# A change to a kernel

A Trainium2 kernel in raw Bass for eight cores. Each change is traced through the code before it is run; then its result is given, and at the end why.

## The inputs

From the reference program:

~~~python
D_MODEL = 1024
BATCH = 1
SEQ = 2048
DEPTH = 1
D_MIX = D_MODEL
D_CONV = D_MIX // 2
CONV_KERNEL = 31
D_GLA_V = D_MIX - D_CONV
D_GLA_K = D_GLA_V // 2
GLA_HEADS = 4
HEAD_K = D_GLA_K // GLA_HEADS
HEAD_V = D_GLA_V // GLA_HEADS
GATE_RANK = 16
GATE_TAU = 16.0
CHUNK = 64
D_FF = ((8 * D_MODEL + 3 * 256 - 1) // (3 * 256)) * 256
D_IN = 2 * D_CONV + 2 * D_GLA_K + 2 * D_GLA_V + GATE_RANK
EPS = 1e-6
kernel_name = "hybrid_conv_gla_adaln_block"
_drawn_inputs = setup_inputs
def setup_inputs(seed: int = 0) -> dict:
    key = jax.random.key(seed)
    ks = jax.random.split(key, 20)
    f32 = jnp.float32
    def nrm(k, shape, scale):
        return jax.random.normal(k, shape, f32) * scale
    return {
        "x": nrm(ks[0], (BATCH, SEQ, D_MODEL), 1.0),
        "c": nrm(ks[1], (BATCH, D_MODEL), 1.0),
        "w_ada": nrm(ks[2], (DEPTH, D_MODEL, 6 * D_MODEL), D_MODEL ** -0.5),
        "b_ada": nrm(ks[3], (DEPTH, 6 * D_MODEL), 0.02),
        "g_mix": 1.0 + nrm(ks[4], (DEPTH, D_MODEL), 0.02),
        "w_in": nrm(ks[5], (DEPTH, D_MODEL, D_IN), D_MODEL ** -0.5),
        "conv_w": nrm(ks[6], (DEPTH, CONV_KERNEL, D_CONV), CONV_KERNEL ** -0.5),
        "conv_b": nrm(ks[7], (DEPTH, D_CONV), 0.02),
        "ln_g": 1.0 + nrm(ks[8], (DEPTH, D_CONV), 0.02),
        "ln_b": nrm(ks[9], (DEPTH, D_CONV), 0.02),
        "w_a2": nrm(ks[10], (DEPTH, GATE_RANK, D_GLA_K), GATE_RANK ** -0.5),
        "b_a2": nrm(ks[11], (DEPTH, D_GLA_K), 0.02),
        "gla_norm_g": 1.0 + nrm(ks[12], (DEPTH, HEAD_V), 0.02),
        "w_out": nrm(ks[13], (DEPTH, D_MIX, D_MODEL), D_MIX ** -0.5),
        "g_ffn": 1.0 + nrm(ks[14], (DEPTH, D_MODEL), 0.02),
        "w_ffn_in": nrm(ks[15], (DEPTH, D_MODEL, 2 * D_FF), D_MODEL ** -0.5),
        "w_ffn_out": nrm(ks[16], (DEPTH, D_FF, D_MODEL), D_FF ** -0.5),
        "w_ada_final": nrm(ks[17], (D_MODEL, 2 * D_MODEL), D_MODEL ** -0.5),
        "b_ada_final": nrm(ks[18], (2 * D_MODEL,), 0.02),
        "g_final": 1.0 + nrm(ks[19], (D_MODEL,), 0.02),
    }
def setup_inputs(seed=0):
    import zlib
    import numpy as np
    out = dict(_drawn_inputs(seed))
    spreads = {}
    factors = {'g_mix': 4.868,
     'conv_b': 48.919,
     'ln_g': 64.0,
     'ln_b': 64.0,
     'b_a2': 8.0,
     'gla_norm_g': 8.0,
     'g_ffn': 15.584,
     'g_final': 9.499,
     'b_ada_final': 3.147}
    for name, (base, spread) in spreads.items():
        noise = np.random.default_rng([zlib.crc32(name.encode()), seed]).standard_normal(out[name].shape)
        drawn = base * np.exp(spread * noise) if base else spread * noise
        out[name] = __import__('jax').numpy.asarray(drawn.astype(out[name].dtype))
    for name, factor in factors.items():
        out[name] = (out[name] * factor).astype(out[name].dtype)
    return out
~~~

## The kernel

This version passes the check below. Parts that the changes do not touch are left out, as marked.

~~~python
from contextlib import ExitStack
import numpy as np
import concourse.bass as bass
from concourse import mybir
ALU = mybir.AluOpType
ACT = mybir.ActivationFunctionType
F32 = mybir.dt.float32
F32R = mybir.dt.float32r
U8 = mybir.dt.uint8
CORES = 8
P = 128
EPS = 1e-6
GATE_TAU = 16.0
C = 128
LEVELS = [64, 32, 16, 8, 4, 2, 1]
T, D = 2048, 1024
OWN = T // CORES
NCH = OWN // C
TAPS, DC = 31, 512
HALO = TAPS - 1
TH = HALO + OWN
KD = D // P
CT = DC // P
RANK, DK = 16, 256
KT = DK // P
HV, DV = 512, 128
HEADS = HV // DV
# ... lines 28 to 30 left out
PT = (T - OWN) // P
KA = RANK + DK
A = KT * NCH
W = 1024
# ... lines 35 to 39 left out
L = range(len(LEVELS))
# ... lines 41 to 44 left out
FIRST = (["a", "k0", "k1", "q0", "q1"] + [f"{s}{j}" for j in range(CT) for s in ("cg", "cv")]
         + [f"v{i}" for i in range(4)])
EARLIER = [n for i in range(PT + 1) for n in [f"xt{i}"] * (i < PT) + [f"xn{i - 1}"] * (i > 0)]
GATES = [f"og{j}" for j in range(CT)]
WOUT = [f"wo{k}" for k in range(KD)]
FFN = [f"{s}{f}" for f in range(FT) for s in ("ga", "up", "dn")]
STREAM = FIRST + EARLIER + GATES + WOUT + FFN
# ... lines 52 to 64 left out
BESIDE_TILE = {2: [("sc2", 6)], 3: [("sc2", 7)]} | {i: [("gt1", i - 4)] for i in range(4, 4 + KD - GT1_LATE)}
BESIDE_OUT = [("gt1", k) for k in range(KD - GT1_LATE, KD)]
BESIDE_FFN = {m * 6 + j: [(LATE[3 + m], 2 * j), (LATE[3 + m], 2 * j + 1)] for m in range(3) for j in range(KD // 2)}
FREED = ([(n + AHEAD + RAW, s) for n in sorted(BESIDE_OWN) for s in BESIDE_OWN[n]]
         + [(PLACE[f"xn{i}"] + RAW, s) for i in sorted(BESIDE_TILE) for s in BESIDE_TILE[i]]
# ... lines 70 to 79 stand in the diff
    NCOL += _n
class Line:
    def __init__(self, sem, names):
        self.sem, self.names, self.next = sem, list(names), 0
        self.at = {n: i + 1 for i, n in enumerate(self.names)}
    def done(self, instruction, name):
        assert self.names[self.next] == name, (self.names[self.next], name)
        self.next = (self.next + 1) % len(self.names)
        instruction.then_inc(self.sem, 1)
    def wait(self, engine, name, unit=0):
        value = unit * len(self.names) + self.at[name]
        if value > 0:
            engine.wait_ge(self.sem, value)
def build_program():
    nc = bass.Bass("TRN2", target_bir_lowering=False)
    def dram(name, shape, dtype=F32, kind="ExternalInput"):
        return nc.dram_tensor(name, shape, dtype, kind=kind).ap()
# ... lines 97 to 106 left out
    d_ada = dram("ada", [8, KD, P, D])
    d_rows = dram("rows", [5, P, D])
    d_win = dram("win", [len(FIRST) + len(GATES), P, W])
    d_xt = dram("xt", [PT, P, W])
    d_xn = dram("xn", [PT, P, W])
# ... lines 112 to 117 stand in the diff
        if name in FIRST:
            return d_win[FIRST.index(name)]
        return {"og": lambda: d_win[len(FIRST) + i], "xt": lambda: d_xt[i], "xn": lambda: d_xn[i],
                "wo": lambda: d_wout[i], "ga": lambda: d_wfi[i], "up": lambda: d_wfi[FT + i],
                "dn": lambda: d_wfo[i]}[s]()
    with ExitStack() as ctx:
        def sem(name):
            return ctx.enter_context(nc.semaphore(name))
# ... lines 126 to 128 left out
        class Region:
            end = 0
            def __init__(self, size):
                self.base = self.next = Region.end
                Region.end += (size + 63) // 64 * 64
                self.limit = Region.end
            def restart(self, at=0):
                self.next = self.base + at
                return self
            def put(self, name, shape, dtype=F32):
                size = int(np.prod(shape)) * (1 if dtype == U8 else 4)
                t = nc.alloc_sbuf_tensor_at(name, [P, *shape], dtype, offset=base + self.next)
                self.next += (size + 31) // 32 * 32
                assert self.next <= self.limit, (name, self.next, self.limit)
                return t
# ... lines 144 to 161 left out
        lo = Region(SPLIT * W * 4).put("lo", [SPLIT, W], F32R)
        r_wka = Region(KD * KA * 4)
# ... lines 164 to 174 left out
        r_xo = Region(KD * TH * 4)
        xo = r_xo.put("xo_sb", [KD, TH])
        sig = r_xo.restart().put("sig", [2, TH])
        cb = r_xo.put("cb", [KA])
        e_at = r_xo.put("e_at", [C])
        e_la = r_xo.put("e_la", [2, DK])
        e_tmp = r_xo.put("e_tmp", [DK])
        e_ksum = r_xo.put("e_ksum", [DK])
        crs = r_xo.put("crs", [OWN])
        h2t = r_xo.restart().put("h2t", [4, OWN])
# ... lines 185 to 191 stand in the diff
        sq = r_wka.restart().put("sq", [D])
        diag = r_wka.put("diag", [NCH, P])
        r_ht = Region(2 * KD * TH * 4)
        h_hi = r_ht.put("h_hi", [KD, TH], F32R)
        h_lo = r_ht.put("h_lo", [KD, TH], F32R)
# ... lines 197 to 201 left out
        r_lq = Region(28 * 1024)
        lev = r_lq.put("lev", [len(LEVELS), A * C])
        ql = r_lq.put("ql", [len(LEVELS), A, 2, C // 2])
# ... lines 205 to 210 stand in the diff
        gt1 = r_lq.put("gt1", [D])
        e_sqo = r_lq.restart(KD * HV * 4).put("e_sqo", [D])
        rows = r_lq.restart().put("rows_sb", [4, D])
        r_qd = Region(4096)
        qd = r_qd.put("qd", [A, 2, C])
# ... lines 216 to 226 left out
        st = r_sv.put("st", [NCH, HEADS, C])
# ... lines 228 to 230 left out
        sil = r_sv.restart().put("sil", [2, OWN])
        af = r_sv.put("af", [2, OWN])
        act_hi = r_sv.put("act_hi", [2, OWN], F32R)
        act_lo = r_sv.put("act_lo", [2, OWN], F32R)
        r_kn = Region(2048)
# ... lines 236 to 254 stand in the diff
        m_bank = [bank[4 + k // 2][:, k % 2 * DK:(k % 2 + 1) * DK] for k in range(KD)]
        out_bank = [[bank[4 + 2 * n + h] for h in range(2)] for n in range(NCH)]
        def vec(name, j=0):
            return vecs[:, COL[name] + j:COL[name] + j + 1]
# ... lines 259 to 269 left out
        loaded = [sem(f"loaded{s}") for s in range(RAW)]
        ada0_in = [sem(f"ada0_in{s}") for s in range(SLOTS0)]
# ... lines 272 to 282 stand in the diff
        gain_v = Line(sem("gain_v"), ["sc1", "gain1"] + [f"sh1-{b}" for b in range(KD // 2)] + ["sh_bc", "cb", "sh2", "sc2", "gain2"])
        xn_a = Line(sem("xn_a"), [f"sq{q}" for q in range(4)] + ["ln", "rstd"])
# ... lines 285 to 289 left out
        wk_v = Line(sem("wk_v"), [f"lo{k}" for k in range(KD)])
        cb_p = Line(sem("cb_p"), ["cb"])
        PROJ = [n for n in FIRST if n[0] != "v"] + [f"vn{n}" for n in range(NCH)]
        BY_V = [f"cv{j}" for j in range(CT)]
# ... lines 294 to 300 stand in the diff
        gl_v = Line(sem("gl_v"), ["min", "la"] + [f"cum{a}" for a in range(A)]
                    + [f"{s}{l}" for l in L for s in ("subq", "subk")] + ["kd"]
                    + [f"{s}{l}" for l in L for s in ("qa", "qb", "k")] + [f"pick{l}" for l in L]
                    + ["pickd0", "pickd1"])
        qd_p = Line(sem("qd_p"), ["qd"])
        ep_t, ep_z, ep_r = (sem(f"ep_{n}") for n in ("turned", "gate", "sums"))
# ... lines 307 to 309 left out
        ev_g = Line(sem("ev_g"), ["min", "la"])
        es_p = sem("es_ksum")
# ... lines 312 to 319 stand in the diff
                     + [n for m in LATE[3:] for n in [f"{m}-lo"] + [f"{m}-{h}" for h in range(2)]] + ["gf"])
        row_a = Line(sem("row_a"), LATE[3:])
        ln_p = Line(sem("ln_p"), ["mean", "v"])
        ln_v = Line(sem("ln_v"), ["c01", "c23", "sum"] + [f"d{j}" for j in range(CT)] + ["q01", "q23", "squares"]
                    + [f"{s}{j}" for s in ("n", "lo") for j in range(CT)])
        ln_a = Line(sem("ln_a"), [f"q{j}" for j in range(CT)] + ["ln", "rstd"]
# ... lines 326 to 364 left out
        def _(sp):
            def stream(name):
                n = PLACE[name]
                if n >= RAW:
                    split(sp, STREAM[n - RAW])
                sp.dma_start(raw[:, n % RAW], source(name)).then_inc(loaded[n % RAW], 16)
            def matrices(s):
                m, k = SUMS[s]
                if s >= 2:
# ... lines 374 to 379 stand in the diff
                for k in range(KD):
                    n = m * KD + k
                    if n >= SLOTS0:
                        before = f"{M01[(n - SLOTS0) // KD]}{(n - SLOTS0) % KD}"
                        m0_v.wait(sp, before)
                    sp.dma_start(ada0[:, n % SLOTS0], d_ada[m, k]).then_inc(ada0_in[n % SLOTS0], 16)
            for n in range(2):
                stream(STREAM[n])
            for to, of in ((eye[:], d_eye), (later[:], d_later[0]), (upto[:], d_later[1]), (valid[:], d_valid),
                           (a2[0:RANK + 1, :], d_a2)):
                sp.dma_start(to, of).then_inc(const_in, 16)
            stream(STREAM[2])
            xn_p.wait(sp, "ss3")
            sp.dma_start(mask_in[:], d_masks).then_inc(masks_in, 16)
            for n in range(3, RAW):
                stream(STREAM[n])
            sp.dma_start(wka[:], d_wka).then_inc(wka_in, 16)
            for s in range(2):
                matrices(s)
# ... lines 399 to 406 stand in the diff
                while following < len(SUMS) and FREED[following - 2][0] <= n:
# ... lines 408 to 410 left out
            for name, n, columns in (("0", 0, slice(0, D)), ("10", 1, half(0)), ("11", 1, half(1))):
                out_v.wait(sp, name)
                sp.dma_start(d_out[chunk(n), columns], e_out[:, n, columns]).then_inc(out_done, 16)
# ... lines 414 to 419 stand in the diff
            m0_p.wait(pool, f"sh1-{KD // 2 - 1}")
            zero_p.done(pool.memset(ql[:], 0.0), "ql")
            set_v.wait(pool, "ksum")
            for i in range(PT + LAG):
                if 1 <= i <= PT:
                    j = i - 1
                    pool.wait_ge(e_gh, i)
                    if j == 0:
                        gl_v.wait(pool, f"pick{L[-1]}")
                    if j >= 2:
                        pool.wait_ge(ep_r, j)
                    pool.tensor_tensor(la_lo[:, j % 2], e_la[:, j % 2], la_hi[:, j % 2].bitcast(F32), ALU.subtract).then_inc(ep_gl, 1)
                if i == 1:
                    gl_p.wait(pool, "diag1")
# ... lines 434 to 436 left out
                if 2 <= i:
# ... lines 438 to 441 left out
                    pool.tensor_tensor(e_ksum[:], e_ksum[:], e_dec[:, j % 2], ALU.add).then_inc(es_p, 1)
# ... lines 443 to 450 left out
        def _(act):
# ... lines 452 to 457 left out
            def earlier_rstd(i, part):
                n = PLACE[f"xn{i}"]
                if part == 0:
# ... lines 461 to 463 left out
                    elif i == 2:
                        gl_p.wait(act, f"lev{L[-1]}")
# ... lines 466 to 472 left out
            def own_first_part(k):
                gain_v.wait(act, f"sh1-{k // 2}")
# ... lines 475 to 500 left out
            def fold(k0, k1):
                for k in range(k0, k1):
                    gain_v.wait(act, "gain1")
                    act.wait_ge(wka_in, 16)
                    wk_a.done(act.activation(wk_hi[:, k], wka[:, k], ACT.Copy, scale=mods["gain1"][:, k:k + 1]), f"hi{k}")
            def own_gate():
                gl_p.wait(act, "z")
# ... lines 508 to 512 left out
            def own_queries():
                proj_a.wait(act, "q1")
                zero_p.wait(act, "qd")
# ... lines 516 to 518 left out
            def own_decays():
# ... lines 520 to 522 left out
                for a in range(A):
                    c = slice(a * C, (a + 1) * C)
                    gl_a.done(act.activation(g_kd[:, c], g_cum[:, c], ACT.Exp, scale=-1.0,
                                             bias=g_cum[:, (a + 1) * C - 1:(a + 1) * C]), f"kdec{a}")
            def own_levels(part):
                ls = slice(0, 4) if part == 0 else slice(4, len(LEVELS))
                gl_v.wait(act, f"subk{3 if part == 0 else L[-1]}")
                gl_a.done(act.activation(lev[:, ls], lev[:, ls], ACT.Exp), f"lexp{part}")
            def own_kn():
                gl_p.wait(act, "kn")
                gl_a.done(act.activation(kn[:].rearrange("p a t -> p (a t)"), bank[5][:], ACT.Copy), "kn")
            def evacuate(name):
# ... lines 535 to 548 left out
                elif name[:2] == "cg":
                    j = int(name[2])
                    if j >= 2:
                        proj_v.wait(act, f"cv{j - 2}")
                    h_v.wait(act, f"lo{KD - 1}")
                    ins = act.activation(sig[:, j % 2], b[:, 0:TH], ACT.Sigmoid)
                else:
                    ins = act.activation(vn[:, int(name[2])], b[:], ACT.Copy)
# ... lines 557 to 568 stand in the diff
                act.wait_ge(ep_z, i + 1)
# ... lines 570 to 576 left out
            def conv_norm(step):
                if step == 0:
                    for j in range(CT):
                        ln_v.wait(act, f"d{j}")
                        ln_a.done(act.activation(csq[j], conv[:, j], ACT.Square), f"q{j}")
                elif step == 1:
                    ln_p.wait(act, "v")
                    ln_a.done(act.activation(crs[:], bank[3][:, OWN:2 * OWN], ACT.Ln, scale=1.0 / DC, bias=eps[:]), "ln")
                    ln_a.wait(act, "ln")
                    ln_a.done(act.activation(crs[:], crs[:], ACT.Exp, scale=-0.5), "rstd")
                else:
                    for j in range(CT):
                        ln_v.wait(act, f"n{j}")
                        ln_a.done(act.activation(conv[:, j], conv[:, j], ACT.Silu, scale=vec("ln_g", j), bias=vec("ln_b", j)),
                                  f"y{j}")
                    for j in range(CT):
                        ln_a.wait(act, f"y{j}")
                        gl_p.wait(act, f"lev{L[-1]}")
                        ln_a.done(act.activation(yc_hi[:, j], conv[:, j], ACT.Copy), f"hi{j}")
            for part in range(2):
# ... lines 597 to 602 stand in the diff
                if 1 <= i <= PT:
# ... lines 604 to 606 left out
                if 1 <= i <= PT:
                    ev_g.wait(act, "la", j)
                    if j >= 2:
                        act.wait_ge(ep_r, j)
# ... lines 611 to 616 left out
                if i < PT:
# ... lines 618 to 621 left out
                    act.activation(e_at[0:RANK, :], bank[i % 2][0:RANK, KA:KA + C], ACT.Copy).then_inc(e_aT, 1)
                if 1 <= i <= PT:
                    act.wait_ge(ep_r, i)
# ... lines 625 to 635 left out
            def row_rstd(line, of, n, m):
# ... lines 637 to 645 left out
                line.done(act.activation(n_rstd[:, m:m + 1], n_ssq[:, 2 * m + 1:2 * m + 2], ACT.Ln, scale=1.0 / D,
                                         bias=n_rstd[:, m:m + 1]), f"ln{n}")
                line.wait(act, f"ln{n}")
                line.done(act.activation(n_rstd[:, m:m + 1], n_rstd[:, m:m + 1], ACT.Exp, scale=-0.5), f"rstd{n}")
            def own_gate_out(j):
                through(act, f"og{j}")
# ... lines 652 to 671 stand in the diff
            for i in range(4):
# ... lines 673 to 699 left out
            for f in range(FT):
# ... lines 701 to 709 left out
                if f in ROW_STEPS[::2]:
# ... lines 711 to 716 left out
                    else:
                        sum_p.wait(act, f"{LATE[LATE.index(m) - 1]}-1")
# ... lines 719 to 726 left out
        def _(dve):
# ... lines 728 to 749 left out
            for k in range(KD - 1):
                mod_step(1, k, every, f"sh1{k}", f"sh1{k - 1}" if k else None)
                if k == 3:
# ... lines 753 to 755 left out
                    gain_v.wait(dve, "sc1")
                    gain_v.done(dve.scalar_tensor_tensor(mods["gain1"][:], mods["m_sc1"][:], 1.0,
                                                         vecs[:, COL["g_mix"]:COL["g_mix"] + KD], ALU.add, ALU.mult), "gain1")
                    gain_v.wait(dve, "gain1")
                    xn_a.wait(dve, "rstd")
                    for j in range(KD):
                        xr_v.done(dve.scalar_tensor_tensor(xo[:, j], xo[:, j], mods["gain1"][:, j:j + 1], xrs[:],
                                                           ALU.mult, ALU.mult), f"xr{j}")
# ... lines 764 to 772 left out
            for k in range(KD):
                h_a.wait(dve, f"hi{k}")
                gain_v.wait(dve, f"sh1-{k // 2}")
# ... lines 776 to 792 left out
                    wk_v.done(dve.scalar_tensor_tensor(wk_lo[:, k], wka[:, k], mods["gain1"][:, k:k + 1],
                                                       wk_hi[:, k].bitcast(F32), ALU.mult, ALU.subtract), f"lo{k}")
            def shift_products():
                cb_p.wait(dve, "cb")
                h_v.wait(dve, f"lo{KD - 1}")
                gain_v.done(dve.tensor_copy(cb[:], bank[7][:, 0:KA]), "cb")
# ... lines 799 to 808 left out
            def own_subtract(l0, l1):
                if l0 == 0:
                    gl_v.wait(dve, f"cum{A - 1}")
                    cb_p.wait(dve, "cb")
# ... lines 813 to 818 left out
            def own_kd():
                gl_a.wait(dve, f"kdec{A - 1}")
                proj_a.wait(dve, "q1")
                gl_v.done(dve.tensor_tensor(g_kd[:], g_kd[:], g_k[:], ALU.mult), "kd")
            def own_levels(l0, l1):
                zero_p.wait(dve, "ql")
# ... lines 825 to 836 left out
            def own_picks(l0, l1):
                if l0 == 0:
                    zero_p.wait(dve, "st")
                for l in range(l0, l1):
                    s = LEVELS[l]
                    gl_p.wait(dve, f"lev{l}")
# ... lines 843 to 847 left out
            def own_diagonal():
                gl_v.wait(dve, f"pick{L[-1]}")
                for n in range(NCH):
                    gl_p.wait(dve, f"diag{n}")
                    gl_v.done(dve.copy_predicated(st[:, n].rearrange("p h t -> p (h t)"), masks[:, len(LEVELS) * NM:
                                                  (len(LEVELS) + 1) * NM], bank[5 + n][:]), f"pickd{n}")
            def conv_input(name):
# ... lines 855 to 857 left out
                proj_a.wait(dve, f"cg{j}")
# ... lines 859 to 899 left out
            set_v.done(dve.memset(e_at[0:RANK + 1, :], 1.0), "eaT")
# ... lines 901 to 909 stand in the diff
                            ln_v.wait(dve, "c23")
                        ln_v.done(dve.tensor_tensor(to, *of, ALU.add), name)
                elif step == 0:
                    ln_p.wait(dve, "mean")
# ... lines 914 to 925 stand in the diff
                        ln_v.done(dve.tensor_tensor(conv[:, j], conv[:, j], crs[:], ALU.mult), f"n{j}")
                else:
                    for j in range(CT):
                        ln_a.wait(dve, f"hi{j}")
                        ln_v.done(dve.tensor_tensor(yc_lo[:, j], conv[:, j], yc_hi[:, j].bitcast(F32), ALU.subtract), f"lo{j}")
            def row_sum(to, name, h, b):
# ... lines 932 to 948 stand in the diff
                gain_v.wait(dve, "sc2")
                gain_v.done(dve.scalar_tensor_tensor(mods["gain2"][:], mods["m_sc2"][:], 1.0,
                                                     vecs[:, COL["g_ffn"]:COL["g_ffn"] + KD], ALU.add, ALU.mult), "gain2")
            def earlier_gate(i):
                gate = e_la[:, i % 2]
                if i >= 2:
# ... lines 955 to 974 stand in the diff
                    e_sq.wait(dve, "rstd", i)
# ... lines 976 to 979 left out
                    if i == 0:
                        gain_v.wait(dve, "cb")
                    dve.scalar_tensor_tensor(e_ka[:, i % 2], bank[i % 2][:, 0:KA], e_rstd[:, i:i + 1], cb[:],
                                             ALU.mult, ALU.add).then_inc(ev_ka, 1)
# ... lines 984 to 990 left out
                    second_part(f"og{i - PT + 1}")
# ... lines 992 to 999 stand in the diff
                    dve.scalar_tensor_tensor(e_dec[:, j % 2], e_ka[:, j % 2, RANK:KA], valid[:, j:j + 1], e_dec[:, j % 2],
                                             ALU.mult, ALU.mult).then_inc(ev_k, 1)
                if i < PT - 1:
# ... lines 1003 to 1010 stand in the diff
                    if j >= 2:
# ... lines 1012 to 1037 stand in the diff
                vector_step(m, k)
            for n in range(NCH):
                second_part(f"wo{5 + n}")
                s_a.wait(dve, f"rstd{n}")
                s_v.done(dve.tensor_scalar(rs[:, n], rs[:, n], vec("gla_g"), HEAD_K ** -0.5, ALU.mult, ALU.mult), f"g{n}")
                og_a.wait(dve, f"og{CT - 1}")
# ... lines 1044 to 1068 left out
            gain_v.wait(dve, "gain2")
            gain_v.wait(dve, "sh2")
# ... lines 1071 to 1091 left out
            for f in range(FT):
# ... lines 1093 to 1106 left out
                ff_v.done(dve.tensor_tensor(act_lo[:, f % 2], af[:, f % 2], act_hi[:, f % 2].bitcast(F32), ALU.subtract), "lo")
                for m, k in BESIDE_FFN.get(f, []):
                    vector_step(m, k)
                if f in ROW_STEPS[::2]:
                    m = LATE[3 + ROW_STEPS.index(f) // 2]
                    row_a.wait(dve, m)
                    if m != "gt2":
                        sum_p.wait(dve, f"{LATE[LATE.index(m) - 1]}-1")
# ... lines 1115 to 1140 left out
        def _(pe):
# ... lines 1142 to 1172 left out
            def project(name):
# ... lines 1174 to 1176 left out
                if p >= 4:
                    before = PROJ[p - 4]
                    (proj_v if before in BY_V else proj_a).wait(pe, before)
# ... lines 1180 to 1186 left out
            def own_gate():
                proj_a.wait(pe, "a")
                gain_v.wait(pe, f"sh1-{KD // 2 - 1}")
# ... lines 1190 to 1194 left out
            def shift_products():
                gain_v.wait(pe, "sh_bc")
# ... lines 1197 to 1201 left out
            def own_kn():
                gl_v.wait(pe, "kd")
                gain_v.wait(pe, f"sh1-{KD // 2 - 1}")
                for a in range(A):
                    ins = pe.transpose(bank[5][:, a * C:(a + 1) * C], g_kd[:, a * C:(a + 1) * C], eye[:])
                gl_p.done(ins, "kn")
            def own_level(l):
# ... lines 1209 to 1215 stand in the diff
                    gl_v.wait(pe, "min")
                    gl_a.wait(pe, "abs")
# ... lines 1218 to 1227 left out
            def own_diagonal():
                gl_a.wait(pe, "qb1")
                for n in range(NCH):
                    gl_v.wait(pe, f"pick{3 + n}")
                    for f in range(KT):
                        ins = pe.matmul(bank[5 + n][:, f * 2 * C:(f + 1) * 2 * C], fn(g_k[:], f, n),
                                        qd[:, f * NCH + n].rearrange("p e t -> p (e t)"), start=True, stop=True)
                    gl_p.done(ins, f"diag{n}")
            def second_shift():
# ... lines 1237 to 1242 stand in the diff
                    s, i = made(name), int(name[1])
                    for m in range(NCH):
                        p = len(PROJ) - NCH + m
                        if i == 0:
                            before = PROJ[p - 4]
                            (proj_v if before in BY_V else proj_a).wait(pe, before)
                        t = slice(HALO + m * C, HALO + (m + 1) * C)
                        ins = three(bank[p % 4][:], [(h_hi[:, 2 * i + k, t], h_lo[:, 2 * i + k, t], hi[:, s, half(k)], lo[:, s, half(k)])
                                                     for k in range(2)], start=i == 0, stop=i == 3)
                    free(ins, name)
                else:
# ... lines 1254 to 1259 stand in the diff
                if i == 0:
                    wk_v.wait(pe, f"lo{KD - 1}")
                if i >= 2:
                    ev_g.wait(pe, "min", i - 2)
                else:
                    for name in PROJ[-4:]:
                        if PROJ.index(name) % 4 == i % 4:
                            (proj_v if name in BY_V else proj_a).wait(pe, name)
# ... lines 1268 to 1270 left out
            def earlier_decays(i):
# ... lines 1272 to 1274 left out
                else:
                    set_a.wait(pe, "upto")
                    for name in PROJ[-4:]:
                        if PROJ.index(name) % 4 == 2:
                            (proj_v if name in BY_V else proj_a).wait(pe, name)
# ... lines 1280 to 1283 left out
                ins.then_inc(ep_r, 1)
            def earlier_turn(i):
                pe.wait_ge(ev_ka, i + 1)
                pe.transpose(bank[i % 2][:, KA:KA + P], e_ka[:, i % 2, 0:P], eye[:]).then_inc(ep_t, 1)
# ... lines 1288 to 1304 left out
            def row_sum(name, h, b):
# ... lines 1306 to 1311 left out
                else:
                    row_v.wait(pe, f"{name}-lo")
                    if name != "gt2":
                        row_v.wait(pe, f"{LATE[LATE.index(name) - 1]}-1")
# ... lines 1316 to 1319 left out
            def conv_norm(step):
                if step == 0:
                    ln_v.wait(pe, "sum")
                    gain_v.wait(pe, "gain2")
                    ln_p.done(pe.matmul(bank[3][:, 0:OWN], ones[:], crs[:], start=True, stop=True), "mean")
                else:
                    ln_v.wait(pe, "squares")
                    ln_p.done(pe.matmul(bank[3][:, OWN:2 * OWN], ones[:], csq[0], start=True, stop=True), "v")
# ... lines 1328 to 1344 left out
            for i in range(1, PT + LAG):
# ... lines 1346 to 1358 left out
                    earlier_decays(i - 1)
                if i >= LAG:
# ... lines 1361 to 1371 stand in the diff
                return h // 2, slice(h % 2 * HEAD_K, (h % 2 + 1) * HEAD_K)
            for h in range(HEADS):
# ... lines 1374 to 1378 left out
            for h in range(HEADS):
                f, r = head(h)
# ... lines 1381 to 1387 stand in the diff
                if k < CT:
                    ln_v.wait(pe, f"lo{k}")
# ... lines 1390 to 1394 left out
            def attend(n):
                b = bank[0 if n == 0 else 3]
                if n == 0:
                    s_a.wait(pe, "s")
                    qd_p.wait(pe, "qd")
# ... lines 1400 to 1486 left out
    return np.concatenate(held, axis=1).astype(np.float32)
def kernel(x, c, w_ada, b_ada, g_mix, w_in, conv_w, conv_b, ln_g, ln_b, w_a2, b_a2, gla_norm_g, w_out, g_ffn,
# ... lines 1489 to 1491 left out
    def columns(v):
        return np.asarray(v).reshape(-1, P).T
    def tile(w):
        return np.asarray(w).reshape(KD, P, -1).transpose(1, 0, 2)
# ... lines 1496 to 1502 stand in the diff
        if s in ("k", "q", "cg", "cv", "og"):
            at = {"k": K, "q": Q, "cg": CG, "cv": CV, "og": OG}[s] + int(i) * P
# ... lines 1505 to 1511 left out
    shared = {
# ... lines 1513 to 1519 left out
        "ada": np.concatenate([ada[[1, 0, 3, 4, 2, 5]], ada_final[[1, 0]]], axis=0),
        "rows": np.stack([np.broadcast_to(np.asarray(v), (P, D)) for v in
                          (b_ada[part(2)], b_ada[part(5)], bf[part(1)], bf[part(0)], g_final)]),
        "win": np.stack(blocks),
# ... lines 1524 to 1529 stand in the diff
    maps = []
    for core in range(CORES):
        own = x[core * OWN:(core + 1) * OWN]
        earlier = before[core * OWN:core * OWN + PT * P].reshape(PT, P, D)[::-1]
# ... lines 1534 to 1543 left out
~~~

## The check

Each version is built for the chip and then run in the instruction-level simulator with its race detector on. The run must end, and the outputs must be finite and agree with the reference within bounds. A version can fail by a data race, a semaphore race, a deadlock, NaN or inf, wrong values, a read of memory that it has not written, or a refusal by the build. The simulator fills memory that was never written with NaN and refuses most reads of bytes that still belong to an earlier tile.

## Change 1, to the kernel above

~~~diff
--- before.py
+++ after.py
@@ -70,10 +70,18 @@
          + [(PLACE["ga0"], s) for s in BESIDE_OUT]
          + [(PLACE[f"dn{f}"] + 3 + RAW, s) for f in sorted(BESIDE_FFN) for s in BESIDE_FFN[f]])
 SUMS = [s for _, s in FREED]
+GROUPS, PARTS = 8, 4
+SHIFTS = 4
+STEP = P // SHIFTS
+CONV_AFTER = {"v0": 0, "v2": 1}
+CONV_TILE = {1: 2, 2: 3}
+CONV_NORM = {5: -1, 8: 0, 10: 1, 13: 2}
+ROWS_OUT = {14: 0, 16: 1, 18: 2, 20: 3}
+ROWS_BACK = {15: 0, 17: 1, 23: 2, 27: 3}
 WV_AFTER = ["xn3", "xn5", "xn7", "xn9"]
 WV_PART = KD // len(WV_AFTER)
 VECS = [("c", KD), ("sh1", KD), ("sc1", KD), ("sh2", KD), ("sc2", KD), ("g_mix", KD), ("g_ffn", KD), ("conv_b", CT),
-        ("ln_g", CT), ("ln_b", CT), ("gla_g", 1), ("taps", TAPS * CT)]
+        ("ln_g", CT), ("ln_b", CT), ("gla_g", 1)]
 COL, NCOL = {}, 0
 for _name, _n in VECS:
     COL[_name] = NCOL
@@ -112,6 +120,8 @@
     d_wout = dram("wout", [KD, P, W])
     d_wfi = dram("wfi", [2 * FT, P, W])
     d_wfo = dram("wfo", [FT, P, W])
+    d_cw = dram("cw", [CT, P, W])
+    d_u = dram("u_rows", [CT, P, TH + 1], kind="Internal")
     d_out = dram("y", [OWN, D], kind="ExternalOutput")
     def source(name):
         s, i = name.rstrip("0123456789"), int(name.lstrip("abcdefghijklmnopqrstuvwxyz") or 0)
@@ -185,7 +195,9 @@
         p_hi = r_xo.restart().put("p_hi", [D], F32R)
         p_lo = r_xo.put("p_lo", [D], F32R)
         ones_r = r_xo.put("ones_r", [P], F32R)
-        e_ka = r_wka.put("e_ka", [2, KA])
+        u4 = [r_wka.put("u4a", [PARTS, TH - 2])]
+        cw = [r_wka.put("cwa", [PARTS * GROUPS, STEP])]
+        e_ka = r_wka.restart().put("e_ka", [2, KA])
         e_dec = r_wka.put("e_dec", [2, DK])
         e_hi = r_wka.put("e_hi", [2, DK], F32R)
         e_lo = r_wka.put("e_lo", [2, DK], F32R)
@@ -205,6 +217,8 @@
         ada0 = r_lq.restart().put("ada0", [SLOTS0, D])
         acc0 = r_lq.put("acc0", [2, D])
         sh_bc = r_lq.restart().put("sh_bc", [KD, P])
+        u4.append(r_lq.restart(7744).put("u4b", [PARTS, TH - 2]))
+        cw.append(r_lq.put("cwb", [PARTS * GROUPS, STEP]))
         wv = r_lq.restart().put("wv_sb", [KD, HV])
         yc_hi = r_lq.put("yc_hi", [CT, OWN], F32R)
         yc_lo = r_lq.put("yc_lo", [CT, OWN], F32R)
@@ -236,19 +250,19 @@
         kn = r_kn.put("kn", [A, P])
         later = r_kn.restart().put("later_sb", [P])
         upto = r_kn.put("upto_sb", [P])
-        r_u = Region(CT * (TH + OWN) * 4)
-        u = r_u.put("u", [CT, TH])
+        r_u = Region(CT * (TH + 1 + OWN) * 4)
+        u = r_u.put("u", [CT, TH + 1])
         conv = r_u.put("conv", [CT, OWN])
+        csq = r_u.restart().put("csq", [CT, OWN])
         x1 = r_u.restart().put("x1", [NCH, D])
         r_m = Region((len(LEVELS) + 1) * NM)
         masks = r_m.put("masks_sb", [(len(LEVELS) + 1) * NM], U8)
         la_lo = r_m.restart().put("la_lo", [2, DK], F32R)
         sog = r_m.restart().put("sog", [CT, OWN])
-        r_s = Region(2 * OWN * 4 + 4 * HALO * 4)
+        r_s = Region(2 * OWN * 4)
         xrs = r_s.put("xrs", [TH])
         la_hi = r_s.restart().put("la_hi", [2, DK], F32R)
-        csq = r_s.restart().put("csq01", [2, OWN])
-        csq = [csq[:, 0], csq[:, 1]] + [r_xo.restart(j * OWN * 4).put(f"csq{j + 2}", [OWN])[:] for j in range(2)]
+        csq = [csq[:, j] for j in range(CT)]
         g_tmp = nc.alloc_sbuf_tensor_at("g_tmp", [P, A * C], F32, offset=base + r_g.base + 5 * A * C * 4)
         assert Region.end <= room, (Region.end, room)
         bank = [ctx.enter_context(nc.psum_tensor(f"bank{b}", [P, NM], F32)) for b in range(8)]
@@ -272,11 +286,13 @@
         ada_in = [sem(f"ada_in{s}") for s in range(2)]
         row_in = [sem(f"row_in{s}") for s in range(5)]
         xown_in = sem("xown_in")
+        rows_out = sem("rows_out")
+        rows_back = [sem(f"rows_back{s}") for s in range(2)]
         out_done = sem("out_done")
         split_hi, split_lo, used = (sem(n) for n in ("split_hi", "split_lo", "used"))
         set_v = Line(sem("set_v"), ["ones", "eps", "aT"] + [f"mask{l}" for l in range(len(LEVELS) + 1)] + ["eaT", "ksum"])
         set_a = Line(sem("set_a"), ["cact", "later", "upto", "ones"])
-        zero_p = Line(sem("zero_p"), ["qd", "st", "ql"])
+        zero_p = Line(sem("zero_p"), ["u", "qd", "st", "ql"])
         M01 = ["sc1", "sh1"]
         m0_v = Line(sem("m0_v"), [f"{m}{k}" for m in M01 for k in range(KD)][:-1] + [f"sh1{KD - 1}-{h}" for h in range(2)])
         m0_p = Line(sem("m0_p"), ["sc1"] + [f"sh1-{b}" for b in range(KD // 2)])
@@ -294,7 +310,8 @@
         proj_a = Line(sem("proj_a"), [n for n in PROJ if n not in BY_V])
         proj_v = Line(sem("proj_v"), [s + str(j) for j in range(CT) for s in ("uh", "cv")])
         og_a = Line(sem("og_a"), GATES)
-        conv_v = Line(sem("conv_v"), [f"{j}t{k}" for k in range(TAPS) for j in range(CT)])
+        conv_p = Line(sem("conv_p"), [f"c{j}" for j in range(CT)])
+        conv_a = Line(sem("conv_a"), [f"c{j}" for j in range(CT)])
         gl_p = Line(sem("gl_p"), ["z", "kn"] + [f"lev{l}" for l in L] + ["diag0", "diag1"])
         gl_a = Line(sem("gl_a"), ["abs", "exp", "ln", "qb0", "qb1", "ecum"] + [f"kdec{a}" for a in range(A)]
                     + ["lexp0", "lexp1", "kn"])
@@ -312,8 +329,6 @@
         ev_ka = sem("ev_ka")
         ev_k = sem("ev_k")
         ev_lo, ep_gl = sem("ev_kdlo"), sem("ep_gatelo")
-        CONV_STEPS = [1, 2, 5, 3]
-        CONV_TILES = [i for i in range(4, PT + 1) if i not in BESIDE_TILE]
         ada_v = Line(sem("ada_v"), [f"{m}{k}" for m, k in SUMS])
         sum_p = Line(sem("sum_p"), ["sh2", "sc2"] + [f"{m}-{h}" for m in LATE[2:] for h in range(2)])
         row_v = Line(sem("row_v"), [f"gt1-{h}" for h in range(2)]
@@ -374,6 +389,24 @@
                     before = SUMS[s - 2]
                     ada_v.wait(sp, f"{before[0]}{before[1]}")
                 sp.dma_start(ada[:, s % 2], d_ada[2 + LATE.index(m), k]).then_inc(ada_in[s % 2], 16)
+            def rows_away(j):
+                proj_v.wait(sp, f"cv{j}")
+                zero_p.wait(sp, "u")
+                sp.dma_start(d_u[j], u[:, j]).then_inc(rows_out, 16)
+            def rows_again(j):
+                b = j // 2
+                if j == 0:
+                    wk_v.wait(sp, f"lo{KD - 1}")
+                    cb_p.wait(sp, "cb")
+                elif j == 2:
+                    gl_p.wait(sp, f"lev{L[-1]}")
+                else:
+                    conv_p.wait(sp, f"c{j - 1}")
+                sp.dma_start(cw[b][:].rearrange("p a m -> p (a m)"), d_cw[j]).then_inc(rows_back[b], 16)
+                sp.wait_ge(rows_out, 16 * (j + 1))
+                for s in range(SHIFTS):
+                    sp.dma_start(u4[b][s * STEP:(s + 1) * STEP], d_u[j].rearrange("(q c) t -> c q t", q=PARTS)[:, :, s:s + TH - 2]
+                                 ).then_inc(rows_back[b], 16)
             sp.dma_start(vecs[:], d_vecs).then_inc(vecs_in, 16)
             sp.dma_start(xo[:], d_xo).then_inc(xo_in, 16)
             for m, name in enumerate(M01):
@@ -399,8 +432,13 @@
             following = 2
             for n in range(RAW, len(STREAM)):
                 stream(STREAM[n])
+                if n in ROWS_OUT:
+                    rows_away(ROWS_OUT[n])
+                if n in ROWS_BACK:
+                    rows_again(ROWS_BACK[n])
                 if STREAM[n] in WV_AFTER:
                     gl_p.wait(sp, f"lev{L[-1]}")
+                    conv_p.wait(sp, f"c{CT - 1}")
                     part = WV_AFTER.index(STREAM[n])
                     k = slice(part * WV_PART, (part + 1) * WV_PART)
                     sp.dma_start(wv[:, k], d_wv[:, k]).then_inc(wv_in, 16)
@@ -414,6 +452,7 @@
             sp.wait_ge(out_done, 16 * 3)
         @block.gpsimd
         def _(pool):
+            zero_p.done(pool.memset(u[:, :, TH:TH + 1], 0.0), "u")
             zero_p.done(pool.memset(qd[:], 0.0), "qd")
             xn_p.wait(pool, "ss3")
             zero_p.done(pool.memset(st[:], 0.0), "st")
@@ -557,12 +596,18 @@
                 proj_a.done(ins, name)
             beside = {2: lambda: fold(0, 4), 3: lambda: (own_gate(), fold(4, KD)), 5: lambda: (own_queries(), own_decays()),
                       8: lambda: own_levels(0), 10: lambda: own_levels(1), 12: own_kn}
+            def conv_out(j):
+                b = bank[6 if j < 2 else 3]
+                conv_p.wait(act, f"c{j}")
+                conv_a.done(act.activation(conv[:, j], b[:, j % 2 * OWN:(j % 2 + 1) * OWN], ACT.Identity, bias=vec("conv_b", j)), f"c{j}")
             for n, name in enumerate(FIRST):
                 if STREAM[n + AHEAD] in FIRST + ["xt0"]:
                     first_part(STREAM[n + AHEAD])
                 evacuate(name)
                 if n in beside:
                     beside[n]()
+                if n and FIRST[n - 1] in CONV_AFTER:
+                    conv_out(CONV_AFTER[FIRST[n - 1]])
             for n in range(NCH):
                 evacuate(f"vn{n}")
             def earlier_gate(i):
@@ -597,6 +642,10 @@
                 earlier_rstd(0, part)
             for i in range(PT + LAG):
                 j = i - 1
+                if i - 1 in CONV_TILE:
+                    conv_out(CONV_TILE[i - 1])
+                if i in (9, 12):
+                    conv_norm((9, 12).index(i))
                 if i == 2:
                     gl_p.wait(act, f"lev{L[-1]}")
                     act.dma_start(gt1[:], d_rows[0]).then_inc(row_in[0], 16)
@@ -652,20 +701,18 @@
                 og_a.done(act.activation(sog[:, j], bank[j % 2][:, 0:OWN], ACT.Silu), f"og{j}")
             gl_v.wait(act, "pickd1")
             own_gate_out(0)
+            conv_norm(2)
             own_gate_out(1)
             s_p.wait(act, "ksum")
             through(act, f"xt{PT - 1}")
             for k in range(KD):
                 s_a.done(act.activation(mt[:, k], bank[2][:, 0:DK], ACT.Copy, scale=mods["m_sh1"][:, k:k + 1]), f"t{k}")
             first_part("wo0")
-            conv_norm(0)
             first_part("wo1")
             own_gate_out(2)
             first_part("wo2")
             s_p.wait(act, "kv")
             s_a.done(act.activation(state0[:], bank[2][:, 0:KT * DV].rearrange("p (f v) -> p f v", f=KT), ACT.Copy), "s")
-            conv_norm(1)
-            conv_norm(2)
             first_part("wo3")
             ln_v.wait(act, f"lo{CT - 1}")
             act.dma_start(x1[:], d_xown.rearrange("n p d -> p n d")).then_inc(xown_in, 16)
@@ -901,9 +948,7 @@
             set_v.done(dve.memset(e_ksum[:], 0.0), "ksum")
             def conv_norm(step):
                 if step == -1:
-                    dve.wait_ge(ep_r, PT)
-                    for j in range(CT):
-                        conv_v.wait(dve, f"{j}t{TAPS - 1}")
+                    conv_a.wait(dve, f"c{CT - 1}")
                     for to, of, name in ((csq[0], (conv[:, 0], conv[:, 1]), "c01"), (csq[1], (conv[:, 2], conv[:, 3]), "c23"),
                                          (crs[:], (csq[0], csq[1]), "sum")):
                         if name == "sum":
@@ -914,12 +959,13 @@
                     for j in range(CT):
                         ln_v.done(dve.scalar_tensor_tensor(conv[:, j], bank[3][:, 0:OWN], -1.0 / DC, conv[:, j],
                                                            ALU.mult, ALU.add), f"d{j}")
+                elif step == 1:
                     for to, of, name in ((csq[0], csq[1], "q01"), (csq[2], csq[3], "q23"), (csq[0], csq[2], "squares")):
                         ln_a.wait(dve, f"q{CT - 1}")
                         if name == "squares":
                             ln_v.wait(dve, "q23")
                         ln_v.done(dve.tensor_tensor(to, to, of, ALU.add), name)
-                elif step == 1:
+                elif step == 2:
                     ln_a.wait(dve, "rstd")
                     for j in range(CT):
                         ln_v.wait(dve, f"d{j}")
@@ -932,17 +978,6 @@
                 dve.wait_ge(row_in[{"gt1": 0, "gt2": 1, "scf": 2, "shf": 3}[name]], 16)
                 sum_p.wait(dve, f"{name}-{h}")
                 row_v.done(dve.tensor_tensor(to[:, half(h)], b[:], to[:, half(h)], ALU.add), f"{name}-{h}")
-            def convolve(first, count):
-                for n in range(first, min(first + count, TAPS * CT)):
-                    k, j = divmod(n, CT)
-                    tap = vec("taps", k * CT + j)
-                    if k == 0:
-                        proj_v.wait(dve, f"cv{j}")
-                        ins = dve.tensor_scalar(conv[:, j], u[:, j, 0:OWN], tap, vec("conv_b", j), ALU.mult, ALU.add)
-                    else:
-                        conv_v.wait(dve, f"{j}t{k - 1}")
-                        ins = dve.scalar_tensor_tensor(conv[:, j], u[:, j, k:k + OWN], tap, conv[:, j], ALU.mult, ALU.add)
-                    conv_v.done(ins, f"{j}t{k}")
             def second_gain():
                 sum_p.wait(dve, "sc2")
                 gain_v.done(dve.tensor_tensor(mods["m_sc2"][:], bank[3][:, 0:KD], vecs[:, COL["sc2"]:COL["sc2"] + KD], ALU.add), "sc2")
@@ -955,20 +990,13 @@
                     dve.wait_ge(ep_gl, i - 1)
                 e_g.wait(dve, "abs", i)
                 ev_g.done(dve.tensor_scalar(gate, bank[i % 2][:, 0:DK], 0.0, 1.0 / GATE_TAU, ALU.min, ALU.mult), "min")
-                some_convolution(0)
                 e_g.wait(dve, "ln", i)
                 ev_g.wait(dve, "min", i)
                 ev_g.done(dve.scalar_tensor_tensor(gate, e_tmp[:], -1.0 / GATE_TAU, gate, ALU.mult, ALU.add), "la")
-            def some_convolution(place):
-                convolve(some_convolution.done, CONV_STEPS[place])
-                some_convolution.done += CONV_STEPS[place]
-            some_convolution.done = 0
             for i in range(PT + LAG):
                 j = i - 1
                 if 2 <= i <= PT:
                     earlier_gate(j)
-                if i > 1:
-                    some_convolution(1)
                 if i + 1 < PT:
                     second_part(f"xt{i + 1}")
                 if i < PT:
@@ -992,8 +1020,6 @@
                 elif i == PT + 1:
                     second_part("og2")
                     second_part("og3")
-                else:
-                    some_convolution(2)
                 if 1 <= i <= PT:
                     dve.wait_ge(e_e, j + 1)
                     dve.wait_ge(ev_ka, j + 1)
@@ -1003,8 +1029,6 @@
                     second_part(f"xn{i}")
                 for m, k in BESIDE_TILE.get(i, []):
                     vector_step(m, k)
-                if i in CONV_TILES:
-                    some_convolution(3)
                 if 1 <= i <= PT:
                     dve.wait_ge(e_h, j + 1)
                     dve.wait_ge(ev_k, j + 1)
@@ -1012,26 +1036,24 @@
                         through(dve, f"xn{j - 2}")
                     dve.scalar_tensor_tensor(e_lo[:, j % 2], e_dec[:, j % 2], e_rstd[:, j:j + 1], e_hi[:, j % 2].bitcast(F32),
                                              ALU.mult, ALU.subtract).then_inc(ev_lo, 1)
-                if i == PT - 2:
+                if i == 6:
                     second_gain()
-            convolve(some_convolution.done, TAPS * CT)
-            conv_norm(-1)
+                if i in CONV_NORM:
+                    conv_norm(CONV_NORM[i])
             through(dve, f"xn{PT - 1}")
             for k in range(KD):
                 s_a.wait(dve, f"t{k}")
                 s_v.done(dve.scalar_tensor_tensor(mt[:, k], m_bank[k], mods["gain1"][:, k:k + 1], mt[:, k], ALU.mult, ALU.add), f"mt{k}")
-            conv_norm(0)
             second_part("wo0")
             second_part("wo1")
+            conv_norm(3)
             s_p.wait(dve, "kv")
             s_a.wait(dve, "s")
             for f in range(KT):
                 ins = dve.scalar_tensor_tensor(state1[:, f], state0[:, f], g_ecum[:, (f * NCH + 1) * C - 1:(f * NCH + 1) * C],
                                                bank[2][:, (KT + f) * DV:(KT + f + 1) * DV], ALU.mult, ALU.add)
             s_v.done(ins, "s1")
-            conv_norm(1)
             second_part("wo2")
-            conv_norm(2)
             second_part("wo3")
             second_part("wo4")
             for m, k in BESIDE_OUT:
@@ -1209,7 +1231,7 @@
                 gl_v.wait(pe, f"k{l}")
                 b = bank[4 + (l + 2) % 4]
                 if l == 0:
-                    gain_v.wait(pe, "gain1")
+                    conv_a.wait(pe, "c1")
                 if l == 1:
                     gain_v.wait(pe, "sh2")
                 if l == 2:
@@ -1237,6 +1259,21 @@
                 ada_v.wait(pe, f"sh2{KD - 1}")
                 gain_v.wait(pe, "cb")
                 column_sum(bank[7], pacc, sum_p, "sh2")
+            def convolve(j):
+                b, buf = bank[6 if j < 2 else 3], j // 2
+                pe.wait_ge(rows_back[buf], 16 * (SHIFTS + 1) * (j % 2 + 1))
+                if j == 0:
+                    gain_v.wait(pe, "gain1")
+                elif j == 2:
+                    proj_a.wait(pe, f"cg{CT - 1}")
+                else:
+                    conv_a.wait(pe, f"c{j - 1}")
+                for g in range(GROUPS):
+                    for q in range(PARTS):
+                        ins = pe.matmul(b[q * STEP:(q + 1) * STEP, j % 2 * OWN:(j % 2 + 1) * OWN], cw[buf][:, q * GROUPS + g],
+                                        u4[buf][:, q, SHIFTS * g:SHIFTS * g + OWN], start=g == 0, stop=g == GROUPS - 1,
+                                        skip_group_check=True)
+                conv_p.done(ins, f"c{j}")
             beside = {2: own_gate, 3: shift_products, 10: second_shift, 12: own_kn}
             for n, name in enumerate(FIRST):
                 if name[0] == "v":
@@ -1254,6 +1291,8 @@
                     free(project(name), name)
                 if n in beside:
                     beside[n]()
+                if name in CONV_AFTER:
+                    convolve(CONV_AFTER[name])
             def earlier_project(i):
                 s = made(f"xt{i}")
                 b = bank[i % 2]
@@ -1361,11 +1400,15 @@
                     free(earlier_update(i - LAG, 1), f"xn{i - LAG}")
                 if i < PT:
                     earlier_gate(i)
+                if i in CONV_TILE:
+                    convolve(CONV_TILE[i])
                 if i == 4:
                     ada_v.wait(pe, f"sc2{KD - 1}")
+                    conv_a.wait(pe, f"c{CT - 1}")
                     column_sum(bank[3], pacc, sum_p, "sc2")
+                if i in (7, 11):
+                    conv_norm((7, 11).index(i))
             gate(2)
-            conv_norm(0)
             s_v.wait(pe, f"mt{KD - 1}")
             pe.wait_ge(wv_in, 16 * len(WV_AFTER))
             def head(h):
@@ -1381,7 +1424,6 @@
                 ins = pe.matmul(bank[2][r, (KT + f) * DV:(KT + f + 1) * DV], kn[:, f * NCH, r], vn[:, 0, h * DV:(h + 1) * DV],
                                 start=True, stop=True)
             s_p.done(ins, "kv")
-            conv_norm(1)
             gate(3)
             def project_out(k, n, h):
                 s = made(f"wo{k}")
@@ -1496,7 +1538,12 @@
     def part(m):
         return slice(m * D, (m + 1) * D)
     vecs = np.concatenate([columns(v) for v in (c, b_ada[part(0)], b_ada[part(1)], b_ada[part(3)], b_ada[part(4)], g_mix, g_ffn,
-                                                conv_b, ln_g, ln_b, gla_norm_g, conv_w[0])], axis=1)
+                                                conv_b, ln_g, ln_b, gla_norm_g)], axis=1)
+    cw = np.zeros((CT, SHIFTS, STEP, PARTS, GROUPS, STEP), np.float32)
+    taps = np.asarray(conv_w[0]).reshape(TAPS, CT, PARTS, STEP)
+    for k in range(TAPS):
+        for m in range(STEP):
+            cw[:, k % SHIFTS, m, :, k // SHIFTS, m] = taps[k, :, :, m]
     heads = {"a": np.concatenate([w_in[:, AL:AL + RANK], w_in[:, CV:CV + P - RANK]], axis=1)}
     for name in FIRST + GATES:
         s, i = name[:-1], name[-1]
@@ -1524,6 +1571,7 @@
         "wout": np.asarray(w_out[0]).reshape(KD, P, W),
         "wfi": wfi.reshape(KD, P, 2 * FT, P).transpose(2, 1, 0, 3).reshape(2 * FT, P, W),
         "wfo": np.asarray(w_ffn_out[0]).reshape(FT, P, W),
+        "cw": cw.reshape(CT, P, W),
     }
     shared = {n: np.ascontiguousarray(a) for n, a in shared.items()}
     before = np.concatenate([np.zeros((T - OWN, D), x.dtype), x], axis=0)
~~~

### Trace

**Step 1, hunks in order.**
- Constants: GROUPS, SHIFTS, STEP and the schedules CONV_AFTER, CONV_TILE, CONV_NORM, ROWS_OUT, ROWS_BACK; taps leave `vecs`.
- DRAM: `d_cw`, and internal `d_u` [4,128,287].
- SBUF: `u4a`/`cwa` in r_wka, `u4b`/`cwb` in r_lq at 7744; `u` widened to TH+1; `csq` laid over `u`; r_s shrinks.
- Semaphores: rows_out, rows_back[2], conv_p, conv_a; zero_p gains "u"; conv_v goes.
- SP: `rows_away`, `rows_again`, calls at positions of the stream loop, and a new conv_p wait before the `wv` load.
- Pool: memset of u's last column.
- ACT: `conv_out`; the norm steps move.
- DVE: `convolve` removed, norm steps renumbered and moved, `second_gain` at i == 6.
- PE: `convolve(j)` into banks 6 and 3; waits on conv_a in own_level(0) and before "sc2"; norm matmuls move.
- Host: the banded `cw` matrix.

**Step 2, sizes.** TH = 286.
- u4a is 4·284·4 = 4544 bytes and cwa 32·32·4 = 4096, together 8640; r_wka is 8·272·4 = 8704. This fits if the cursor is at the base. The old e_ka/e_dec/e_hi/e_lo took 2176+3·2048 = 8320 from that cursor, so it was within 384 of the base; the line that resets it is left out.
- u4b ends at 7744+4544 = 12288, cwb at 16384, inside 28672.
- r_u is 4·543·4 = 8688, rounded to 8704. u takes 4592, padded to 4608, and conv 4096: exactly 8704.
- la_hi needs 2048, and r_s is 2048.
- r_u's rounded size is unchanged (8672 also rounded to 8704), and r_s and vecs shrink, so the total does not grow here.

**Step 3, does the convolution index correctly?** Partition s·32+c of part q holds u row q·32+c shifted by s. The source slice `s:s + TH - 2` ends at 3+284 = 287, the width of d_u. The moving slice `SHIFTS * g:SHIFTS * g + OWN` ends at 28+256 = 284. Tap k = 4g+s pairs with `cw[:, k % SHIFTS, m, :, k // SHIFTS, m]`. For k = 31 the weight stays zero and the extra column is zeroed by Pool, so 0·NaN does not arise; `zero_p.wait(sp, "u")` orders that memset before the copy. The values are right.

**Step 4, are the matmuls legal?** K = 128, M = 32, N = 256, with output partitions q·32 at 0, 32, 64, 96. The Trainium skill's PSUM page says first_mm clears the bank for the quadrants written. The four q groups are in different quadrants, so interleaving them is harmless. c1 clears bits beside c0's finished columns, and only bits are cleared.

**Step 5, can rows_back be met by a mixture of loads?** Each `rows_again(j)` adds 16·(1+4) = 80. PE waits for 80·(j%2+1): 80, 160 on buffer 0 and 80, 160 on buffer 1. The second load into a buffer waits `conv_p.wait(sp, f"c{j - 1}")`, which follows the PE's full 80. No mixing.

**Step 6, what must happen before c3?** `convolve(3)` runs at PE tile i = 2 and begins with `pe.wait_ge(rows_back[buf], 16 * (SHIFTS + 1) * (j % 2 + 1))`, that is rows_back[1] ≥ 160. Only rows_again(2) and rows_again(3) increment rows_back[1], 80 each. So c3 needs rows_again(3) to have been issued by SP. On which trip is that?

`ROWS_BACK = {15: 0, 17: 1, 23: 2, 27: 3}` gives n = 27.

**Step 7, SP's earlier trips.** FIRST has 5 + 2·4 + 4 = 17 names, indices 0 to 16. PT = (2048−256)/128 = 14, so EARLIER interleaves: xt0 = 17, xt1 = 18, xn0 = 19, xt2 = 20, xn1 = 21, xt3 = 22, xn2 = 23, xt4 = 24, xn3 = 25, xt5 = 26, xn4 = 27.

- n = 14, 16, 18, 20: rows_away(0..3).
- n = 15, 17: rows_again(0), (1).
- n = 23: rows_again(2), after lev6.
- n = 25: STREAM[25] = "xn3", which is the first entry of `WV_AFTER = ["xn3", "xn5", "xn7", "xn9"]`. The new line `conv_p.wait(sp, f"c{CT - 1}")` runs: conv_p ≥ 4, since conv_p's names are c0..c3.
- n = 27: rows_again(3), behind that wait on the same SP queue.

Is there another way for conv_p to reach 4? Its increments come only from `conv_p.done(ins, f"c{j}")`, once per j in order; the fourth is c3. c3 needs 160 on rows_back[1], but only 80 has been issued. SP waits for PE, and PE waits for a DMA that SP has not yet issued. The cycle is closed.

**Step 8, could a hidden constant undo this?** RAW is not printed, but the loop is `range(RAW, len(STREAM))`. All four `wv` parts are issued in that loop, and PE waits `16 * len(WV_AFTER)`, so the passing version needs RAW ≤ 25. Then n = 25 precedes n = 27 for any allowed RAW. A RAW above 14 would skip rows_away(0) and stall `rows_out` as well. The visible WV_AFTER is an unchanged context line. The cycle does not depend on timing.

**Step 9, remaining places: a race met before the stall?**
- cwa/u4a over wka, sq and diag: rows_again(0) waits wk_v lo7 and cb_p "cb". The fold reads precede lo through wk_hi.
- e_ka over u4a: DVE writes it after the projection of tile 0, which PE issues after c1; the page on TensorE says matmuls complete in program order.
- u4b/cwb over lev/ql: held by gl_p lev6.
- Bank 6: own_level(0) waits `conv_a.wait(pe, "c1")`, and c1 waits conv_a c0. Bank 3: c2 waits proj_a cg3, PROJ index 11, the last user of p%4 == 3; c3 waits conv_a c2.
- csq over u: DVE waits conv_a c3, later than the rows' last read.

None of these opens a race in the printed lines.

**Step 10, other moved waits.** The norm at tiles 5, 8, 10, 13 on DVE matches ACT's 9, 12 and PE's 7, 11 through named ln_* entries. It lies beyond the stall, because conv_norm(-1) waits conv_a c3, which never comes.

**Step 11, weighing.** Layout, legality and values close. The added `wv` wait at stream position 25 requires c3, whose rows are loaded at position 27 by the same queue. This holds on every schedule, so the forecast is that SP, then PE, and then the rest stop for ever.

Verdict before the run: it deadlocks (chance of passing: 3 in 100).

### Result

The version deadlocked.

~~~text
DeadlockException: Deadlock detected!
simulate(): machine quiescent with 5 timeline(s) still parked — deadlock:
  Core 0: PE waits for SP, SP waits for PE.
  Core 0: PE is stuck at I-3799 (EventSemaphore, just before kernel.py:1273): rows_back1 (Sem126) is 80 and must be >= 160. SP I-303 (DMACopy, kernel.py:405) would add 16, but comes 7 instructions after I-296, where SP is stuck; 4 more instructions would add to it.
  Core 0: SP is stuck at I-296 (EventSemaphore, just before kernel.py:444): conv_p (Sem148) is 3 and must be >= 4. PE I-3832 (Matmult, kernel.py:1273) would add 1, but comes 33 instructions after I-3799, where PE is stuck.
  Core 0: ACT is stuck at I-947 (EventSemaphore, just before kernel.py:602): conv_p (Sem148) is 3 and must be >= 4. PE I-3832 (Matmult, kernel.py:1273) would add 1, but comes 33 instructions after I-3799, where PE is stuck.
  Core 0: PL is stuck at I-598 (EventSemaphore, just before kernel.py:470): e_gatehi (Sem162) is 2 and must be >= 3. ACT I-961 (Activation, kernel.py:660) would add 1, but comes 14 instructions after I-947, where ACT is stuck; 11 more instructions would add to it.
  Core 0: DVE is stuck at I-2215 (EventSemaphore, just before kernel.py:992): e_g (Sem158) is 6 and must be >= 7. ACT I-951 (Activation, kernel.py:617) would add 1, but comes 4 instructions after I-947, where ACT is stuck; 35 more instructions would add to it.
~~~

## Trying a fix

Steps 6 and 7: rows_back1 holds 80 of 160 and conv_p 3 of 4 because position 27 follows the xn3 wait. Position 25 runs rows_again(3) first. Also, rows_again(2), which waits for 48 on rows_out, is made to await all 64.

~~~diff
--- before.py
+++ after.py
@@ -78,5 +78,5 @@
 CONV_NORM = {5: -1, 8: 0, 10: 1, 13: 2}
 ROWS_OUT = {14: 0, 16: 1, 18: 2, 20: 3}
-ROWS_BACK = {15: 0, 17: 1, 23: 2, 27: 3}
+ROWS_BACK = {15: 0, 17: 1, 23: 2, 25: 3}
 WV_AFTER = ["xn3", "xn5", "xn7", "xn9"]
 WV_PART = KD // len(WV_AFTER)
@@ -404,5 +404,5 @@
                     conv_p.wait(sp, f"c{j - 1}")
                 sp.dma_start(cw[b][:].rearrange("p a m -> p (a m)"), d_cw[j]).then_inc(rows_back[b], 16)
-                sp.wait_ge(rows_out, 16 * (j + 1))
+                sp.wait_ge(rows_out, 16 * (j + 1 if j < 2 else CT))
                 for s in range(SHIFTS):
                     sp.dma_start(u4[b][s * STEP:(s + 1) * STEP], d_u[j].rearrange("(q c) t -> c q t", q=PARTS)[:, :, s:s + TH - 2]
~~~

The failing run had SP at position 25 with conv_p at 3, so rows_again(3) finds c2 done and issues its 80 before SP waits for c3. PE was already at that wait. All four rows_away calls precede position 23, so waiting for 64 there adds no cycle. The norm steps beyond tile 3 have not run yet, and left-out lines could hide a fault there; their printed waits line up. Chance of passing: 82 in 100.

The patched version passed the check.

The run confirms that the stall is gone and the norm steps finish; the patched version was not run on a chip. `25: 3` cures the cycle. The `rows_out` hunk was not tested alone, so no run shows its need. The hunk makes the third copy back also await the fourth row copy. The first `wv` part still waits for c3, though its 4096 bytes end below u4b at 7744; that wait could start with the second part.

## Why change 1 failed

The rule is in the code: one queue cannot pass its own unmet wait, so a load that the awaited result needs has to be issued before that wait or on another queue. Before the change the `wv` load waited for `lev` matmuls alone, and the convolution ran on DVE from `u` in SBUF, with no rows for SP to bring back. A chip would hang too, since both waits stand in the program and no timing meets them.

The trace in hindsight. Steps 6 and 7 decided it, and they hold on recount. Step 2's r_wka cursor rests on a left-out line; step 8's bound on RAW is derived from printed lines.

The trace passed over one place, the count on rows_out that four copies share. The DMA page of the Trainium skill warns that a later copy's early counts can fill a wait when two copies in flight share one semaphore. The patched version waits there for all four copies. The failing run named only the stall, so harm from the smaller count was shown by no run.

To carry over. When a change adds a wait to a queue that also issues loads, list the order in which the queue meets them: check that no load the awaited result needs stands behind the wait on that same queue.
